# A change to a kernel

A Trainium2 kernel in Tile for eight cores. Each change is traced through the code before it is run; then its result is given, and at the end why.

## The inputs

From the reference program:

~~~python
D_MODEL = 2048
BATCH = 1
SEQ = 256
DEPTH = 1
D_MIX = D_MODEL
ATTN_WIDTH = D_MIX // 2
HGRN_WIDTH = D_MIX - ATTN_WIDTH
ATTN_HEAD_DIM = 128
N_ATTN_HEADS = ATTN_WIDTH // ATTN_HEAD_DIM
HGRN_HEAD_DIM = 128
N_HGRN_HEADS = HGRN_WIDTH // HGRN_HEAD_DIM
IN_COLS = 3 * ATTN_WIDTH + 4 * HGRN_WIDTH
MOBA_BLOCK = 256
MOBA_TOPK = 3
MOBA_Q_BLOCK = 64
HGRN_CHUNK = 64
N_GROUPS = 4
EXPERTS_PER_GROUP = 4
N_EXPERTS = N_GROUPS * EXPERTS_PER_GROUP
TOPK_IN_GROUP = 2
D_EXPERT = D_MODEL // 2
RMS_EPS = 1e-6
kernel_name = "hymba_moba_hgrn2_hmoe_block"
_drawn_inputs = setup_float32
def setup_float32(seed: int = 0) -> dict:
    key = jax.random.key(0)
    ks = jax.random.split(key, 16)
    f32 = jnp.float32
    def nrm(k, shape, scale):
        return jax.random.normal(k, shape, f32) * scale
    return {
        "x": nrm(ks[0], (BATCH, SEQ, D_MODEL), 1.0),
        "norm_mix_g": 1.0 + nrm(ks[1], (DEPTH, D_MODEL), 0.02),
        "w_in": nrm(ks[2], (DEPTH, D_MODEL, IN_COLS), D_MODEL ** -0.5),
        "hgrn_lb_logits": nrm(ks[3], (DEPTH + 1, HGRN_WIDTH), 0.5),
        "hgrn_out_norm_g": 1.0 + nrm(ks[4], (DEPTH, HGRN_HEAD_DIM), 0.02),
        "w_out": nrm(ks[5], (DEPTH, D_MIX, D_MODEL), D_MIX ** -0.5),
        "norm_ffn_g": 1.0 + nrm(ks[6], (DEPTH, D_MODEL), 0.02),
        "w_group_router": nrm(ks[7], (DEPTH, D_MODEL, N_GROUPS), D_MODEL ** -0.5),
        "b_group_router": nrm(ks[8], (DEPTH, N_GROUPS), 0.01),
        "w_expert_router": nrm(ks[9], (DEPTH, N_GROUPS, D_MODEL, EXPERTS_PER_GROUP), D_MODEL ** -0.5),
        "b_expert_router": nrm(ks[10], (DEPTH, N_GROUPS, EXPERTS_PER_GROUP), 0.01),
        "w_gate": nrm(ks[11], (DEPTH, N_EXPERTS, D_MODEL, D_EXPERT), D_MODEL ** -0.5),
        "w_up": nrm(ks[12], (DEPTH, N_EXPERTS, D_MODEL, D_EXPERT), D_MODEL ** -0.5),
        "w_down": nrm(ks[13], (DEPTH, N_EXPERTS, D_EXPERT, D_MODEL), D_EXPERT ** -0.5),
        "final_norm_g": 1.0 + nrm(ks[14], (D_MODEL,), 0.02),
    }
def setup_float32(seed=0):
    import zlib
    import numpy as np
    out = dict(_drawn_inputs(seed))
    spreads = {}
    factors = {'hgrn_out_norm_g': 3.393,
     'b_group_router': 6.41,
     'b_expert_router': 21.365,
     'final_norm_g': 7.759,
     'norm_ffn_g': 4.038}
    for name, (base, spread) in spreads.items():
        noise = np.random.default_rng([zlib.crc32(name.encode()), seed]).standard_normal(out[name].shape)
        drawn = base * np.exp(spread * noise) if base else spread * noise
        out[name] = __import__('jax').numpy.asarray(drawn.astype(out[name].dtype))
    for name, factor in factors.items():
        out[name] = (out[name] * factor).astype(out[name].dtype)
    return out
def setup_inputs():
    return {k: jnp.asarray(v).astype(jnp.bfloat16) for k, v in setup_float32(0).items()}
~~~

## The kernel

This version passes the check below.

~~~python
import numpy as np
from concourse import mybir, bass
BF = mybir.dt.bfloat16
F16 = mybir.dt.float16
F32 = mybir.dt.float32
U8 = mybir.dt.uint8
I32 = mybir.dt.int32
ALU = mybir.AluOpType
ACTF = mybir.ActivationFunctionType
AX = mybir.AxisListType
N_CORES = 8
T = 256
D = 2048
H = 128
EPS = 1e-6
KT = D // 128
FE = 1024
FT = FE // 128
CAP = 64
INFLIGHT = 4
NEG = -1e30
GROUPS = [list(range(N_CORES))]
def input_shard_spec():
    A = ("core_a", "core_b", "hbm")
    return {
        "w_gate": (None, A, None, None),
        "w_up": (None, A, None, None),
        "w_down": (None, A, None, None),
        "w_out": (None, None, A),
        "hgrn_lb_logits": (None, A),
        "w_group_router": (None, A, None),
        "w_expert_router": (None, None, A, None),
    }
def kernel(tc, ins, outs):
    nc = tc.nc
    vec, act, pool, pe, sp = nc.vector, nc.scalar, nc.gpsimd, nc.tensor, nc.sync
    pid_sp = sp.partition_id()
    pid_v = vec.partition_id()
    pid_pe = pe.partition_id()
    core = np.zeros((N_CORES, 128, 2), np.float32)
    for r in range(N_CORES):
        core[r, :, 0] = 2.0 ** (-(r + 1))
        core[r, :, 1] = 1.0 if r == 0 else 0.0
    dco = nc.inline_tensor(core, name="cstco")
    x_d = ins["x"][0].rearrange("(p n) d -> p n d", n=2)
    win_d = ins["w_in"][0].rearrange("(k p) c -> p k c", p=128)
    out_d = outs[0][0].rearrange("(p n) d -> p n d", n=2)
    NX = T - CAP
    ET = mybir.EngineType
    with (
        tc.manual_schedule(engines={ET.PE, ET.Activation, ET.DVE, ET.Pool, ET.SP}),
        tc.sbuf_pool(name="keep", bufs=1) as keep,
        tc.sbuf_pool(name="wgu", bufs=1) as wgu,
        tc.psum_pool(name="ps", bufs=8) as psp,
    ):
        def bank(shape, dt=F32):
            return psp.tile(shape, dt, tag="bank", name="bank")
        cco = keep.tile([128, 2], F32, name="cco")
        on = keep.tile([128, 128], BF, name="on")
        idb = keep.tile([128, 128], BF, name="idb")
        id16 = keep.tile([128, 128], F16, name="id16")
        id32 = keep.tile([128, 128], F32, name="id32")
        on32 = keep.tile([128, 128], F32, name="on32")
        us = keep.tile([128, 128], BF, name="us")
        iota = keep.tile([128, T], F16, name="iota")
        rev = keep.tile([128, 4], F32, name="rev")
        epsb = keep.tile([128, 1], F32, name="epsb")
        rv = keep.tile([1, 2048 + 128 + 20], BF, name="rv")
        gb = keep.tile([128, D], BF, name="gb")
        def rsqrt(dst, src):
            act.activation(dst, src, ACTF.Ln, bias=epsb[:, 0:1])
            act.activation(dst, dst, ACTF.Exp, scale=-0.5)
        wmoe = {}
        chain = []
        todo = []
        def sync_after(i, j, why):
            tc.add_manual_dep(
                i.ins, j.ins.name,
                mybir.DependencyInfo(mybir.DependencyClass.Sync, mybir.DependencyReason.DATA),
                reason=why,
            )
        def issue(n, after=None):
            for _ in range(min(n, len(todo))):
                mk, src = todo.pop(0)
                i = sp.dma_start(out=mk(), in_=src)
                chain.append(i)
                if len(chain) > INFLIGHT:
                    sync_after(i, chain[-1 - INFLIGHT], "bound the loads in flight")
                if after is not None:
                    sync_after(i, after, "leave the DMA engines to this send")
                    after = None
        def load_gu(nm, e, pl):
            src = ins[nm][0, e].rearrange("(k p) f -> p k f", p=128)
            for fp in range(4):
                for kh in range(2):
                    def mk(key=(nm, e, fp, kh), tag=f"{nm}{e}{fp}{kh}"):
                        wmoe[key] = pl.tile([128, 8, 256], BF, name=tag, tag=tag)
                        return wmoe[key][:]
                    todo.append((mk, src[:, 8 * kh:8 * kh + 8, 256 * fp:256 * fp + 256]))
        wz = keep.tile([128, 512], BF, name="wz")
        def warm(n, w=512):
            pw = bank([128, 512])
            for _ in range(n):
                pe.matmul(pw[:, 0:w], lhsT=on[:], rhs=wz[:, 0:w], start=True, stop=True)
        x1all = keep.tile([128, 8, 2, 256], BF, name="x1all")
        x1mine = keep.tile([128, 2, 256], BF, name="x1mine")
        lgmine = keep.tile([128, 2, 21], F32, name="lgmine")
        lgall = keep.tile([128, 8, 2, 21], F32, name="lgall")
        bias20 = keep.tile([128, 20], F32, name="bias20")
        g2T = keep.tile([128, KT], F32, name="g2T")
        with tc.sbuf_pool(name="ph1", bufs=1) as ph:
            wc = ph.tile([128, KT, 384], BF, name="wc", tag="wc")
            hT = ph.tile([128, KT, T], F16, name="hT", tag="hT")
            NL = 8
            kqt = ph.tile([128, 2, NL, T], F16, name="kqt")
            junk = ph.tile([128, 2, D], BF, name="junk", tag="jx")
            sdist = ph.tile([128, 2, T], F32, name="sdist")
            psnd = ph.tile([128, 8, T], F16, name="psnd", tag="psnd")
            prcv = ph.tile([128, 8 * T], F16, name="prcv")
            xt = ph.tile([128, 2, D], BF, name="xt")
            wa = ph.tile([128, KT, 256], BF, name="wa", tag="wa")
            wb = ph.tile([128, KT, 256], BF, name="wb", tag="wb")
            rows = ph.tile([16, 128], BF, name="rows")
            pool.dma_start(out=rows[0:16, :], in_=ins["norm_mix_g"][0].rearrange("(k p) -> k p", p=128))
            for c in range(4):
                (sp, act)[c % 2].dma_start(out=xt[:, :, c * 512:c * 512 + 512], in_=x_d[:, :, c * 512:c * 512 + 512])
            rows2 = ph.tile([18, 128], BF, name="rows2")
            act.dma_start(out=rows2[0:16, :], in_=ins["norm_ffn_g"][0].rearrange("(k p) -> k p", p=128))
            act.dma_start(out=rows2[16:18, :], in_=ins["hgrn_lb_logits"][:, :])
            act.preload_act_table_set("natural_log_exp_and_others")
            pid_a = act.partition_id()
            cb = pid_sp * 896
            for h in range(2):
                sp.dma_start(out=wa[:, 8 * h:8 * h + 8, :], in_=win_d[:, 8 * h:8 * h + 8, bass.ds(cb, 256)])
            sp.dma_start(out=wb[:], in_=win_d[:, :, bass.ds(cb + 256, 256)])
            for h in range(2):
                sp.dma_start(out=wc[:, 8 * h:8 * h + 8, :], in_=win_d[:, 8 * h:8 * h + 8, bass.ds(cb + 512, 384)])
            wsl = [wa[:, :, 0:128], wa[:, :, 128:256], wb[:, :, 0:128], wb[:, :, 128:256]] + [wc[:, :, i * 128:i * 128 + 128] for i in range(3)]
            sp.dma_start(out=cco[:], in_=dco[bass.ds(pid_sp, 1), :, :].rearrange("a p c -> (a p) c"))
            sp.dma_start(out=rv[0:1, 0:D], in_=ins["final_norm_g"][:].unsqueeze(0))
            sp.dma_start(out=rv[0:1, D:D + 128], in_=ins["hgrn_out_norm_g"][:, :])
            sp.dma_start(out=rv[0:1, D + 128:D + 132], in_=ins["b_group_router"][:, :])
            sp.dma_start(out=rv[0:1, D + 132:D + 148], in_=ins["b_expert_router"][0].rearrange("g e -> (g e)").unsqueeze(0))
            load_gu("w_gate", 0, wgu)
            load_gu("w_up", 0, wgu)
            load_gu("w_gate", 1, wgu)
            issue(5)
            blkA = tc.collective(replica_groups=GROUPS, shared_outs=[prcv[:]], sems=1)
            cc = blkA.__enter__()
            pool.memset(on[:], 1.0)
            pool.affine_select(idb[:], on[:], [[-1, 128]], ALU.is_equal, 0.0, base=0, channel_multiplier=1)
            pool.memset(epsb[:], EPS)
            pool.memset(wz[:], 0.0)
            pool.memset(on32[:], 1.0)
            pool.affine_select(id32[:], on32[:], [[-1, 128]], ALU.is_equal, 0.0, base=0, channel_multiplier=1)
            pool.tensor_copy(id16[:], id32[:])
            pool.memset(psnd[:], 0.0)
            pool.affine_select(us[:], on[:], [[1, 128]], ALU.is_gt, 0.0, base=0, channel_multiplier=-1)
            for i in range(4):
                pool.memset(rev[:, i:i + 1], 4.0 - i)
            pool.iota(iota[:], [[1, T]], base=0, channel_multiplier=0, allow_small_or_imprecise_dtypes=True)
            kt_, qt_ = kqt[:, 0], kqt[:, 1]
            pool.memset(kqt[:], 0.0)
            a16 = [ph.tile([128, 128], F16, name=f"a16{i}") for i in range(3)]
            ti = ph.tile([128, 2, 128], I32, name="ti")
            pool.iota(ti[:, 0, :], [[1, 128]], base=0, channel_multiplier=0)
            pool.iota(ti[:, 1, :], [[0, 128]], base=0, channel_multiplier=1)
            pool.iota(sdist[:], [[-128, 2], [1, T]], base=0, channel_multiplier=-1, allow_small_or_imprecise_dtypes=True)
            gl = ph.tile([128, 36], F32, name="gl")
            def norm_rows(src, c0, nr):
                pr = bank([128, 18], BF)
                pe.transpose(pr[:, 0:nr], src[0:nr, :], idb[0:nr, 0:nr])
                vec.tensor_copy(gl[:, c0:c0 + nr], pr[:, 0:nr])
            norm_rows(rows, 0, 16)
            for k in range(KT):
                pt = bank([128, 2, 128], BF)
                for n in range(2):
                    pe.transpose(pt[:, n, :], xt[:, n, k * 128:(k + 1) * 128], idb[:])
                dst = hT[:, k, :].rearrange("d (j n) -> d n j", n=2)
                if k % 2:
                    act.activation(dst, pt[:], ACTF.Copy, scale=gl[:, k:k + 1])
                else:
                    vec.tensor_scalar(dst, pt[:], gl[:, k:k + 1], None, ALU.mult)
            ssq = ph.tile([128, 2], F32, name="ssq")
            rstd = ph.tile([128, 2], F32, name="rstd")
            act.activation(junk[:, 0, :], xt[:, 0, :], ACTF.Square, scale=D ** -0.5, accum_out=ssq[:, 0:1])
            vec.scalar_tensor_tensor(junk[:, 1, :], xt[:, 1, :], 1.0 / D, xt[:, 1, :], ALU.mult, ALU.mult, accum_out=ssq[:, 1:2])
            rsqrt(rstd[:], ssq[:])
            dg = ph.tile([128, 2, 128], F32, name="dg")
            for n in range(2):
                vec.tensor_scalar(dg[:, n, :], id32[:], rstd[:, n:n + 1], None, ALU.mult)
            rstdB = ph.tile([128, T], F32, name="rstdB")
            norm_rows(rows2, 16, 18)
            lbt = ph.tile([128, 4], F32, name="lbt")
            vec.tensor_scalar(lbt[:, 0:1], gl[:, 32:33], gl[:, 33:34], None, ALU.subtract)
            vec.tensor_scalar(lbt[:, 0:1], lbt[:, 0:1], -80.0, 80.0, ALU.max, ALU.min)
            act.activation(lbt[:, 1:2], lbt[:, 0:1], ACTF.Exp, scale=-1.0)
            vec.tensor_scalar(lbt[:, 2:3], lbt[:, 1:2], 1.0, None, ALU.add)
            vec.reciprocal(lbt[:, 2:3], lbt[:, 2:3])
            vec.tensor_tensor(lbt[:, 3:4], lbt[:, 1:2], lbt[:, 2:3], ALU.mult)
            vec.tensor_copy(g2T[:], gl[:, 16:32])
            vec.tensor_tensor(ti[:, 0, :], ti[:, 0, :], ti[:, 1, :], ALU.bitwise_xor)
            lvl = ph.tile([128, 8, 128], U8, name="lvl")
            for lv in range(2, 9):
                vec.tensor_scalar(lvl[:, lv - 1, :], ti[:, 0, :], 256 >> lv, None, ALU.is_lt)
            pps = [bank([128, T]) for _ in range(7)]
            def proj(j, k0, k1):
                for k in range(k0, k1):
                    pe.matmul(pps[j][:], lhsT=wsl[j][:, k, :], rhs=hT[:, k, :], start=(k == 0), stop=(k == KT - 1))
            proj(0, 0, 8)
            proj(1, 0, 8)
            proj(0, 8, 16)
            proj(1, 8, 16)
            prb = bank([128, 2, 128])
            for n in range(2):
                pe.matmul(prb[:, n, :], lhsT=on32[:], rhs=dg[:, n, :], start=True, stop=True)
            vec.tensor_copy(rstdB[:].rearrange("d (j n) -> d n j", n=2), prb[:])
            pool.tensor_scalar(sdist[:], sdist[:], cco[:, 0:1], None, ALU.mult)
            pool.affine_select(sdist[:], sdist[:], [[128, 2], [-1, T]], ALU.is_ge, NEG, base=0, channel_multiplier=1)
            gnb = ph.tile([128, 148], F32, name="gnb")
            for j in range(7):
                if j >= 2:
                    proj(j, 0, 16)
                slot = (pid_v * -1 + (j + 8)) & 7
                ev = vec.tensor_tensor(psnd[:, bass.ds(slot, 1), :].rearrange("p a t -> p (a t)"), pps[j][:], rstdB[:], ALU.mult)
                if j == 4:
                    pgb = bank([128, 148])
                    pe.matmul(pgb[:], lhsT=on[0:1, :], rhs=rv[0:1, D:D + 148], start=True, stop=True)
                    act.activation(gnb[:], pgb[:], ACTF.Copy)
                    pool.tensor_copy(bias20[:], gnb[:, 128:148])
            (s0,) = cc.sems
            i0 = cc.remote_dma_broadcast_einops(prcv[:].rearrange("p (r f) -> p r f", r=8), psnd[:], remote_sem=s0, rearrange="R p S f -> S p R f")
            cc.wait_inc(s0, i0, acquire=[prcv[:]])
            blkA.__exit__(None, None, None)
            oall = ph.tile([128, 2, 8, T], F16, name="oall", tag="wb")
            blkB = tc.collective(replica_groups=GROUPS, shared_outs=[oall[:], x1all[:], lgall[:]], sems=4)
            cc = blkB.__enter__()
            wo = ph.tile([128, 2, 8, 256], BF, name="wo", tag="wa")
            wr = ph.tile([128, 5, 2, 4], BF, name="wr")
            g2o = ph.tile([128, 2], BF, name="g2o")
            todo[:0] = [((lambda a=a: wo[:, a, :, :]), ins["w_out"][0, a * 1024:(a + 1) * 1024].rearrange("(r p) c -> p r c", p=128)) for a in range(2)]
            issue(1, ev)
            sp.dma_start(out=wr[:, 0, :, :], in_=ins["w_group_router"][0].rearrange("(p j) e -> p j e", j=2))
            sp.dma_start(out=wr[:, 1:5, :, :], in_=ins["w_expert_router"][0].rearrange("g (p j) e -> p g j e", j=2))
            sp.dma_start(out=g2o[:], in_=ins["norm_ffn_g"][0][bass.ds(pid_sp * 256, 256)].rearrange("(p j) -> p j", j=2))
            issue(8)
            def got(t, pid, a=0, w=T):
                slot = ((pid + (t + 1)) >> 3).with_bounds(min_val=0, max_val=1) + t
                return prcv[:, bass.ds(slot * T + a, w)]
            wrf = ph.tile([128, 2, 20], F32, name="wrf")
            g2of = ph.tile([128, 2], F32, name="g2of")
            def f32t(nm):
                return ph.tile([128, T], F32, name=nm)
            fl = ph.tile([128, 8, T], F32, name="fl", tag="jx")
            ef, eq, l1, l2, l3, r1, kk, qq = (fl[:, i, :] for i in range(8))
            bc = f32t("bc")
            r2 = ph.tile([128, T], F32, name="r2", tag="r2")
            fc = ph.tile([128, 2, T], F16, name="fc")
            jks = ph.tile([128, 256], BF, name="jks")
            vec.tensor_scalar(fc[:, 0, :], got(4, pid_v), -80.0, None, ALU.max)
            vec.tensor_scalar(fc[:, 1, :], got(3, pid_v), -80.0, None, ALU.max)
            act.activation(ef, fc[:, 0, :], ACTF.Exp, scale=-1.0)
            act.activation(l2, ef, ACTF.Ln, bias=1.0)
            act.activation(l1, ef, ACTF.Ln, scale=lbt[:, 2:3], bias=1.0)
            act.activation(eq, fc[:, 1, :], ACTF.Exp, scale=-1.0)
            act.activation(l3, eq, ACTF.Ln, bias=1.0)
            act.activation(r1, l2, ACTF.Exp, scale=-1.0)
            act.activation(r2[:], l3, ACTF.Exp, scale=-1.0)
            sc = ph.tile([128, 2, T], F32, name="sc")
            mx = ph.tile([128, 2], F32, name="mx")
            sm = ph.tile([128, 2], F32, name="sm")
            pr16 = ph.tile([128, 2, T], F16, name="pr16")
            for n in range(2):
                w = 128 * (n + 1)
                pss = bank([128, T])
                pe.matmul(pss[:, 0:w], lhsT=got(0, pid_pe, n * 128, 128), rhs=got(1, pid_pe, 0, w), start=True, stop=True)
                vec.scalar_tensor_tensor(sc[:, n, 0:w], pss[:, 0:w], H ** -0.5, sdist[:, n, 0:w], ALU.mult, ALU.add)
            ptv = bank([128, 6, 128], F16)
            for n in range(2):
                pe.transpose(ptv[:, n, :], got(2, pid_pe, n * 128, 128), id16[:])
                pe.transpose(ptv[:, 2 + n, :], got(5, pid_pe, n * 128, 128), id16[:])
                pe.transpose(ptv[:, 4 + n, :], got(6, pid_pe, n * 128, 128), id16[:])
            vec.tensor_tensor_scan(bc[:], l1, l2, 0.0, ALU.add, ALU.subtract)
            k16 = ph.tile([128, T], F16, name="k16")
            q16 = ph.tile([128, T], F16, name="q16")
            LV = (1, 2, 3, 4, 5, 6, 7, 0)
            dd = ph.tile([128, NL, T], F32, name="dd", tag="wc")
            ee = ph.tile([128, NL, T], F32, name="ee", tag="hT")
            def hv(a, lv):
                return a.rearrange("p (k h j) -> p k h j", h=2, j=(T >> lv) // 2)
            def decay(i):
                lv = LV[i]
                hb = (T >> lv) // 2
                bv = hv(bc[:], lv)
                mid = bv[:, :, 0, hb - 1:hb].broadcast_to([128, bv.shape[1], hb])
                dv = hv(dd[:, i, :], lv)
                vec.tensor_tensor(dv[:, :, 1, :], bv[:, :, 1, :], mid, ALU.subtract)
                (vec if i % 4 == 0 else pool).tensor_tensor(dv[:, :, 0, :], mid, bv[:, :, 0, :], ALU.subtract)
                if i % 2:
                    act.activation(ee[:, i - 1:i + 1, :], dd[:, i - 1:i + 1, :], ACTF.Exp)
            def scaled(i):
                lv = LV[i]
                vec.tensor_tensor(hv(qt_[:, i, :], lv)[:, :, 1, :], hv(ee[:, i, :], lv)[:, :, 1, :], hv(qq, lv)[:, :, 1, :], ALU.mult)
                (vec if i % 4 == 0 else pool).tensor_tensor(hv(kt_[:, i, :], lv)[:, :, 0, :], hv(ee[:, i, :], lv)[:, :, 0, :], hv(kk, lv)[:, :, 0, :], ALU.mult)
            vv = ph.tile([128, 4, 128], F16, name="vv")
            va16, v16 = vv[:, 0:2, :], vv[:, 2:4, :]
            decay(0)
            decay(1)
            vec.scalar_tensor_tensor(kk, ef, lbt[:, 3:4], r1, ALU.mult, ALU.mult)
            vec.tensor_tensor(qq, got(3, pid_v), r2[:], ALU.mult)
            decay(2)
            decay(3)
            for n in range(2):
                w = 128 * (n + 1)
                vec.tensor_reduce(mx[:, n:n + 1], sc[:, n, 0:w], AX.X, ALU.max, negate=True)
                act.activation(sc[:, n, 0:w], sc[:, n, 0:w], ACTF.Exp, bias=mx[:, n:n + 1], accum_out=sm[:, n:n + 1])
            decay(4)
            decay(5)
            for i in range(4):
                scaled(i)
            decay(6)
            decay(7)
            act.activation(vv[:], ptv[:, 0:4, :], ACTF.Copy)
            act.activation(k16[:], kk, ACTF.Copy)
            act.activation(q16[:], qq, ACTF.Copy)
            for i in range(4, 8):
                scaled(i)
            def score(s):
                pa = bank([128, 2, 128])
                for i in range(2):
                    sl = slice(i * 128, i * 128 + 128)
                    if s == 7:
                        pe.matmul(pa[:, i, :], lhsT=k16[:, sl], rhs=q16[:, sl], start=True, stop=True)
                    else:
                        pe.matmul(pa[:, i, :], lhsT=kt_[:, s, sl], rhs=qt_[:, s, sl], start=True, stop=True)
                for i in range(2):
                    if s == 0:
                        act.activation(a16[i][:], pa[:, i, :], ACTF.Copy)
                    else:
                        vec.copy_predicated(a16[i][:], lvl[:, s, :], pa[:, i, :])
            for s in range(3):
                score(s)
            vec.reciprocal(sm[:], sm[:])
            for n in range(2):
                w = 128 * (n + 1)
                vec.tensor_scalar(pr16[:, n, 0:w], sc[:, n, 0:w], sm[:, n:n + 1], None, ALU.mult)
            ppt = bank([128, 3, 128], F16)
            pe.transpose(ppt[:, 0, :], pr16[:, 0, 0:128], id16[:])
            pe.transpose(ppt[:, 1, :], pr16[:, 1, 0:128], id16[:])
            pe.transpose(ppt[:, 2, :], pr16[:, 1, 128:256], id16[:])
            pT = ph.tile([128, 3, 128], F16, name="pT")
            act.activation(pT[:], ppt[:], ACTF.Copy)
            for s in range(3, 5):
                score(s)
                warm(1, 256)
            poa = bank([128, 2, 128])
            pe.matmul(poa[:, 0, :], lhsT=va16[:, 0, :], rhs=pT[:, 0, :], start=True, stop=True)
            pe.matmul(poa[:, 1, :], lhsT=va16[:, 0, :], rhs=pT[:, 1, :], start=True, stop=False)
            pe.matmul(poa[:, 1, :], lhsT=va16[:, 1, :], rhs=pT[:, 2, :], start=False, stop=True)
            oa = ph.tile([128, T], F16, name="oa")
            act.activation(oa[:], poa[:].rearrange("p n t -> p (n t)"), ACTF.Copy)
            s0, s1, s2, s3 = cc.sems
            i0 = cc.remote_dma_broadcast_einops(oall[:, 0, :, :], oa[:], remote_sem=s0, repeat="R p f -> S p R f")
            gc = ph.tile([128, 2, H], F32, name="gc", tag="r2")
            eg = ph.tile([128, 2, H], F32, name="eg")
            sg = ph.tile([128, 2, H], F32, name="sg")
            vec.tensor_scalar(gc[:], ptv[:, 4:6, :], -80.0, None, ALU.max)
            act.activation(eg[:], gc[:], ACTF.Exp, scale=-1.0)
            act.activation(eg[:], eg[:], ACTF.Ln, bias=1.0)
            act.activation(eg[:], eg[:], ACTF.Exp, scale=-1.0)
            vec.tensor_tensor(sg[:], ptv[:, 4:6, :], gnb[:, 0:128].unsqueeze(1).broadcast_to([128, 2, H]), ALU.mult)
            for s in range(5, 8):
                score(s)
                warm(1, 256)
            pc = bank([128, 128])
            pe.matmul(pc[:], lhsT=kt_[:, 7, 0:128], rhs=qt_[:, 7, 128:256], start=True, stop=True)
            act.activation(a16[2][:], pc[:], ACTF.Copy)
            por = bank([128, 2, H])
            pe.matmul(por[:, 0, :], lhsT=a16[0][:], rhs=v16[:, 0, :], start=True, stop=True)
            pe.matmul(por[:, 1, :], lhsT=a16[2][:], rhs=v16[:, 0, :], start=True, stop=False)
            pe.matmul(por[:, 1, :], lhsT=a16[1][:], rhs=v16[:, 1, :], start=False, stop=True)
            warm(4)
            vec.tensor_tensor(sg[:], sg[:], eg[:], ALU.mult)
            pool.tensor_copy(g2of[:], g2o[:])
            for j in range(2):
                pool.tensor_scalar(wrf[:, j, :].rearrange("p (a e) -> p a e", e=4), wr[:, :, j, :], g2of[:, j:j + 1], None, ALU.mult)
            ors = ph.tile([128, 2], F32, name="ors")
            on16 = ph.tile([128, 2, H], F16, name="on16")
            for n in range(2):
                act.activation(jks[:, 0:H], por[:, n, :], ACTF.Square, scale=H ** -0.5, accum_out=ors[:, n:n + 1])
            rsqrt(ors[:], ors[:])
            for n in range(2):
                vec.scalar_tensor_tensor(on16[:, n, :], por[:, n, :], ors[:, n:n + 1], sg[:, n, :], ALU.mult, ALU.mult)
            pot = bank([128, 2, 128], F16)
            for n in range(2):
                pe.transpose(pot[:, n, :], on16[:, n, :], id16[:])
            orr = ph.tile([128, T], F16, name="orr")
            ev = vec.tensor_copy(orr[:], pot[:].rearrange("p n t -> p (n t)"))
            i1 = cc.remote_dma_broadcast_einops(oall[:, 1, :, :], orr[:], remote_sem=s1, repeat="R p f -> S p R f")
            issue(2, ev)
            cc.wait_inc(s0, i0, acquire=[oall[:, 0, :, :]])
            cc.wait_inc(s1, i1, acquire=[oall[:, 1, :, :]])
            x1fT = ph.tile([128, 2, 2, 256], F32, name="x1fT", tag="psnd")
            x1f = x1fT[:, 0]
            x1T = x1fT[:, 1].rearrange("p n (j c) -> p n j c", j=2)
            x1p = [bank([128, 256]), bank([128, 256])]
            for a in range(2):
                for n in range(2):
                    for r in range(8):
                        lhs = oall[:, a, r, :].rearrange("p (j n) -> p n j", n=2)[:, n, :]
                        pe.matmul(x1p[n][:], lhsT=lhs, rhs=wo[:, a, r, :], start=(a == 0 and r == 0), stop=(a == 1 and r == 7))
            plg = bank([128, 2, 20])
            ptt = []
            for n in range(2):
                vec.tensor_tensor(x1f[:, n, :], x1p[n][:], xt[:, n, bass.ds(pid_v * 256, 256)], ALU.add)
                ptt.append(bank([128, 2, 128]))
                for j in range(2):
                    pe.transpose(ptt[n][:, j, :], x1f[:, n, :].rearrange("p (c j) -> p j c", j=2)[:, j, :], id32[:])
                act.activation(x1mine[:, n, :], x1f[:, n, :], ACTF.Copy)
            i2 = cc.remote_dma_broadcast_einops(x1all[:], x1mine[:], remote_sem=s2, repeat="R p n f -> S p R n f")
            for n in range(2):
                vec.tensor_copy(x1T[:, n, :, :], ptt[n][:])
                act.activation(jks[:], x1f[:, n, :], ACTF.Square, scale=D ** -0.5, accum_out=lgmine[:, n, 20:21])
                for j in range(2):
                    pe.matmul(plg[:, n, :], lhsT=x1T[:, n, j, :], rhs=wrf[:, j, :], start=(j == 0), stop=(j == 1))
            ev = vec.tensor_copy(lgmine[:, :, 0:20], plg[:])
            i3 = cc.remote_dma_broadcast_einops(lgall[:], lgmine[:], remote_sem=s3, repeat="R p n f -> S p R n f")
            issue(4, ev)
            cc.wait_inc(s2, i2, acquire=[x1all[:]])
            cc.wait_inc(s3, i3, acquire=[lgall[:]])
            blkB.__exit__(None, None, None)
        with tc.sbuf_pool(name="moe", bufs=1, reuse_waits="tile") as mp:
            warm(12)
            load_gu("w_up", 1, mp)
            CH = ((0, 512), (512, 512), (1024, 512), (1536, 256), (1792, 256))
            nfree = 0
            for c, (c0, cw) in enumerate(CH):
                nh = cw // 256
                fs = FT // nh
                for e in range(2):
                    src = ins["w_down"][0, e].rearrange("(k p) d -> p k d", p=128)
                    for h in range(nh):
                        pl, tg = wgu, ("w_gate0" if nfree < 8 else "w_up0") + f"{nfree % 8 // 2}{nfree % 2}"
                        nfree += 1
                        def mk(e=e, c=c, h=h, pl=pl, tg=tg, fs=fs, cw=cw):
                            w = pl.tile([128, fs, cw], BF, name=f"wd{e}{c}{h}", tag=tg)
                            for f in range(fs):
                                wmoe["w_down", e, c, h * fs + f] = w[:, f, :]
                            return w[:]
                        todo.append((mk, src[:, h * fs:(h + 1) * fs, c0:c0 + cw]))
            issue(len(todo))
            def mt(nm, *sh):
                return mp.tile([128, *sh], F32, name=nm)
            lgs = mt("lgs", 2, 21)
            vec.tensor_reduce(lgs[:], lgall[:].rearrange("p r n f -> p n f r"), AX.X, ALU.add)
            rs = mt("rs", 2)
            rsqrt(rs[:], lgs[:, :, 20])
            lg = mt("lg", 2, 20)
            for n in range(2):
                vec.scalar_tensor_tensor(lg[:, n, :], lgs[:, n, 0:20], rs[:, n:n + 1], bias20[:], ALU.mult, ALU.add)
            lge = lg[:, :, 4:20].rearrange("p n (g e) -> p n g e", e=4)
            lgg = lg[:, :, 0:4]
            rev4 = rev[:].unsqueeze(1).unsqueeze(1).broadcast_to([128, 2, 4, 4])
            rev2 = rev[:].unsqueeze(1).broadcast_to([128, 2, 4])
            def b4(a):
                return a.unsqueeze(3).broadcast_to([128, 2, 4, 4])
            def b2(a):
                return a.unsqueeze(2).broadcast_to([128, 2, 4])
            m1, n1, m2, n2 = (mt(nm, 2, 4) for nm in ("m1", "n1", "m2", "n2"))
            s1_, s2_, el2, c2 = (mt(nm, 2, 4, 4) for nm in ("s1_", "s2_", "el2", "c2"))
            gm, gn_ = mt("gm", 2), mt("gn_", 2)
            gs, ge = mt("gs", 2, 4), mt("ge", 2, 4)
            TT = vec.tensor_tensor
            vec.tensor_reduce(m1[:], lge, AX.X, ALU.max)
            vec.tensor_reduce(gm[:], lgg, AX.X, ALU.max)
            TT(s1_[:], lge, b4(m1[:]), ALU.is_equal)
            TT(gs[:], lgg, b2(gm[:]), ALU.is_equal)
            TT(s1_[:], s1_[:], rev4, ALU.mult)
            TT(gs[:], gs[:], rev2, ALU.mult)
            vec.tensor_reduce(n1[:], s1_[:], AX.X, ALU.max)
            vec.tensor_reduce(gn_[:], gs[:], AX.X, ALU.max)
            TT(s1_[:], s1_[:], b4(n1[:]), ALU.is_equal)
            TT(gs[:], gs[:], b2(gn_[:]), ALU.is_equal)
            vec.scalar_tensor_tensor(el2[:], s1_[:], NEG, lge, ALU.mult, ALU.add)
            TT(ge[:], lgg, b2(gm[:]), ALU.subtract)
            vec.tensor_reduce(m2[:], el2[:], AX.X, ALU.max)
            TT(s2_[:], el2[:], b4(m2[:]), ALU.is_equal)
            e2 = mt("e2", 2, 4)
            TT(e2[:], m2[:], m1[:], ALU.subtract)
            TT(s2_[:], s2_[:], rev4, ALU.mult)
            act.activation(ge[:], ge[:], ACTF.Exp)
            act.activation(e2[:], e2[:], ACTF.Exp)
            vec.tensor_reduce(n2[:], s2_[:], AX.X, ALU.max)
            TT(s2_[:], s2_[:], b4(n2[:]), ALU.is_equal)
            TT(c2[:], s1_[:], s2_[:], ALU.add)
            def own(a):
                return a[:].rearrange("p n g e -> p n (g e)")[:, :, bass.ds(pid_v * 2, 2)]
            def ownb(a):
                return a[:, :, bass.ds((pid_v >> 1).with_bounds(min_val=0, max_val=3), 1)].broadcast_to([128, 2, 2])
            selb = mp.tile([128, 6], BF, name="selb")
            vec.memset(selb[:, 0:2], 0.0)
            TT(selb[:, 2:6].rearrange("p (n e) -> p n e", e=2), own(c2), ownb(gs), ALU.mult)
            ppos = bank([128, 4])
            pe.matmul(ppos[:], lhsT=us[:], rhs=selb[:, 2:6], start=True, stop=False)
            pe.matmul(ppos[:], lhsT=on[:], rhs=selb[:, 0:4], start=False, stop=True)
            pcnt = bank([128, 2])
            pe.matmul(pcnt[:], lhsT=on[:], rhs=selb[:, 2:4], start=True, stop=False)
            pe.matmul(pcnt[:], lhsT=on[:], rhs=selb[:, 4:6], start=False, stop=True)
            posm = mt("posm", 4)
            vec.tensor_scalar(posm[:], selb[:, 2:6], -1000.0, 1000.0, ALU.mult, ALU.add)
            TT(posm[:], posm[:], ppos[:], ALU.add)
            oh = mp.tile([128, 4, CAP], F16, name="oh")
            pgm = mp.tile([128, 2, 128], F16, name="pgm")
            pcm = mp.tile([128, 2, 128], F16, name="pcm")
            TT(oh[:], iota[:, 0:CAP].unsqueeze(1).broadcast_to([128, 4, CAP]), posm[:].unsqueeze(2).broadcast_to([128, 4, CAP]), ALU.is_equal)
            for n in range(2):
                vec.tensor_scalar(pgm[:, n, :], oh[:, 2 * n:2 * n + 2, :].rearrange("p a s -> p (a s)"), rs[:, n:n + 1], None, ALU.mult)
            hg = mp.tile([128, KT, 128], F16, name="hg", tag="hg")
            for k4 in range(KT // 4):
                pgt = bank([128, 4, 128])
                for kk_ in range(4):
                    k = k4 * 4 + kk_
                    r, hf = k // 2, k % 2
                    for n in range(2):
                        pe.matmul(pgt[:, kk_, :], lhsT=x1all[:, r, n, hf * 128:hf * 128 + 128], rhs=pgm[:, n, :], start=(n == 0), stop=(n == 1))
                for kk_ in range(4):
                    k = k4 * 4 + kk_
                    if k % 2:
                        act.activation(hg[:, k, :], pgt[:, kk_, :], ACTF.Copy, scale=g2T[:, k:k + 1])
                    else:
                        vec.tensor_scalar(hg[:, k, :], pgt[:, kk_, :], g2T[:, k:k + 1], None, ALU.mult)
            gw = mt("gw", 2)
            vec.tensor_reduce(gw[:], ge[:], AX.X, ALU.add)
            w1, w2 = mt("w1", 2, 4), mt("w2", 2, 4)
            vec.scalar_tensor_tensor(w1[:], e2[:], 1.0, b2(gw[:]), ALU.add, ALU.mult)
            vec.reciprocal(w1[:], w1[:])
            TT(w2[:], e2[:], w1[:], ALU.mult)
            ocmb, oc2 = mt("ocmb", 2, 2), mt("oc2", 2, 2)
            TT(ocmb[:], own(s1_), ownb(w1), ALU.mult)
            TT(oc2[:], own(s2_), ownb(w2), ALU.mult)
            TT(ocmb[:], ocmb[:], oc2[:], ALU.add)
            TT(ocmb[:], ocmb[:], ownb(gs), ALU.mult)
            for n in range(2):
                TT(pcm[:, n, :].rearrange("p (e s) -> p e s", e=2), oh[:, 2 * n:2 * n + 2, :], ocmb[:, n, :].unsqueeze(2).broadcast_to([128, 2, CAP]), ALU.mult)
            base = mp.tile([128, 2, D], BF, name="base", tag="base")
            for n in range(2):
                act.activation(base[:, n, :].rearrange("p (r c) -> p r c", r=8), x1all[:, :, n, :], ACTF.Copy, scale=cco[:, 1:2])
            cnti = mp.tile([128, 3], I32, name="cnti")
            vec.tensor_copy(cnti[:, 0:2], pcnt[:])
            vec.tensor_tensor(cnti[:, 2:3], cnti[:, 0:1], cnti[:, 1:2], ALU.max)
            hid = mp.tile([128, 2, FT, CAP], BF, name="hid")
            for e in range(2):
                gu = []
                for nm in ("w_gate", "w_up"):
                    pgu = bank([128, FT, CAP])
                    for f in range(FT):
                        for k in range(KT):
                            pe.matmul(pgu[:, f, :], lhsT=wmoe[nm, e, f // 2, k // 8][:, k % 8, f % 2 * 128:f % 2 * 128 + 128], rhs=hg[:, k, e * CAP:(e + 1) * CAP],
                                      start=(k == 0), stop=(k == KT - 1))
                    gu.append(pgu)
                    if e == 0 and nm == "w_gate":
                        pct = bank([128, 2, 128], F16)
                        for n in range(2):
                            pe.transpose(pct[:, n, :], pcm[:, n, :], id16[:])
                        cT = mp.tile([128, 2, 128], F16, name="cT")
                        vec.tensor_copy(cT[:], pct[:])
                    if nm == "w_gate":
                        sl_ = mp.tile([128, FT, CAP], F32, name="silu", tag="silu")
                        vec.tensor_scalar(sl_[:], pgu[:], -80.0, None, ALU.max)
                        act.activation(sl_[:], sl_[:], ACTF.Exp, scale=-1.0)
                        act.activation(sl_[:], sl_[:], ACTF.Ln, bias=1.0)
                        act.activation(sl_[:], sl_[:], ACTF.Exp, scale=-1.0)
                        vec.tensor_tensor(sl_[:], pgu[:], sl_[:], ALU.mult)
                if e == 0:
                    for i in range(4):
                        pgb = bank([128, 512])
                        pe.matmul(pgb[:], lhsT=on[0:1, :], rhs=rv[0:1, i * 512:(i + 1) * 512], start=True, stop=True)
                        act.activation(gb[:, i * 512:(i + 1) * 512], pgb[:], ACTF.Copy)
                vec.tensor_tensor(hid[:, e], sl_[:], gu[1][:], ALU.mult)
            def overflow(op):
                for e in range(2):
                    pgx = op.tile([128, 2, NX], F16, name="pgx", tag="pgx")
                    pcx = op.tile([128, 2, NX], F16, name="pcx", tag="pcx")
                    for n in range(2):
                        i = 2 * n + e
                        vec.tensor_scalar(pgx[:, n, :], iota[:, CAP:T], posm[:, i:i + 1], rs[:, n:n + 1], ALU.is_equal, ALU.mult)
                        vec.tensor_scalar(pcx[:, n, :], iota[:, CAP:T], posm[:, i:i + 1], ocmb[:, n, e:e + 1], ALU.is_equal, ALU.mult)
                    hgx = op.tile([128, KT, NX], F16, name="hgx", tag="hgx")
                    for k in range(KT):
                        pgt = bank([128, NX])
                        for n in range(2):
                            pe.matmul(pgt[:], lhsT=x1all[:, k // 2, n, k % 2 * 128:k % 2 * 128 + 128], rhs=pgx[:, n, :], start=(n == 0), stop=(n == 1))
                        vec.tensor_scalar(hgx[:, k, :], pgt[:], g2T[:, k:k + 1], None, ALU.mult)
                    pcT = op.tile([128, 2, 2, 128], F16, name="pcT", tag="pcT")
                    pa = bank([128, 2, 128], F16)
                    pb = bank([64, 2, 128], F16)
                    for n in range(2):
                        pe.transpose(pa[:, n, :], pcx[:, n, 0:128], id16[:])
                        pe.transpose(pb[:, n, :], pcx[:, n, 128:NX], id16[:])
                    vec.tensor_copy(pcT[:, 0], pa[:])
                    vec.tensor_copy(pcT[0:64, 1], pb[:])
                    hidx = op.tile([128, FT, NX], BF, name="hidx", tag="hidx")
                    for f in range(FT):
                        ps = []
                        for nm in ("w_gate", "w_up"):
                            w = op.tile([128, KT, 128], BF, name="wx", tag="x" + nm)
                            pool.dma_start(out=w[:], in_=ins[nm][0, e].rearrange("(k p) f -> p k f", p=128)[:, :, f * 128:f * 128 + 128])
                            p = bank([128, NX])
                            for k in range(KT):
                                pe.matmul(p[:], lhsT=w[:, k, :], rhs=hgx[:, k, :], start=(k == 0), stop=(k == KT - 1))
                            ps.append(p)
                        t = op.tile([128, NX], F32, name="tx", tag="tx")
                        vec.tensor_scalar(t[:], ps[0][:], -80.0, None, ALU.max)
                        act.activation(t[:], t[:], ACTF.Exp, scale=-1.0)
                        act.activation(t[:], t[:], ACTF.Ln, bias=1.0)
                        act.activation(t[:], t[:], ACTF.Exp, scale=-1.0)
                        vec.tensor_tensor(t[:], ps[0][:], t[:], ALU.mult)
                        vec.tensor_tensor(hidx[:, f, :], ps[1][:], t[:], ALU.mult)
                    for c in range(8):
                        cs = slice(c * 256, c * 256 + 256)
                        w = op.tile([128, FT, 256], BF, name="wx", tag="xw_down")
                        pool.dma_start(out=w[:], in_=ins["w_down"][0, e].rearrange("(k p) d -> p k d", p=128)[:, :, cs])
                        yx = op.tile([128, 2, 256], BF, name="yx", tag="yx")
                        for h, m in ((0, 128), (1, 64)):
                            py = bank([m, 256])
                            for f in range(FT):
                                pe.matmul(py[:], lhsT=hidx[:, f, h * 128:h * 128 + m], rhs=w[:, f, :], start=(f == 0), stop=(f == FT - 1))
                            vec.tensor_copy(yx[0:m, h, :], py[:])
                        for n in range(2):
                            po = bank([128, 256])
                            pe.matmul(po[:], lhsT=pcT[:, 0, n, :], rhs=yx[:, 0, :], start=True, stop=False)
                            pe.matmul(po[:], lhsT=pcT[0:64, 1, n, :], rhs=yx[0:64, 1, :], start=False, stop=True)
                            vec.tensor_tensor(base[:, n, cs], base[:, n, cs], po[:], ALU.add)
            cnt = nc.values_load(cnti[0:1, 2:3], min_val=0, max_val=T, skip_runtime_bounds_check_because="a count of the 256 tokens")
            with tc.If(cnt > CAP):
                with tc.sbuf_pool(name="ovf", bufs=1) as op:
                    overflow(op)
            tp_ = tc.sbuf_pool(name="tail", bufs=1, reuse_waits="tile")
            tp = tp_.__enter__()
            def tt(nm, *sh):
                return tp.tile([128, *sh], F32, name=nm)
            NCH = len(CH)
            selm = tp.tile([128, 16], BF, name="selm")
            selw = tt("selw", 16)
            vec.tensor_reduce(selw[:], idb[:].rearrange("p (r a) -> p a r", a=16), AX.X, ALU.add)
            vec.tensor_copy(selm[:], selw[:])
            snd = [tp.tile([128, 2, cw], BF, name=f"snd{c}") for c, (c0, cw) in enumerate(CH)]
            rcv = [tp.tile([128, 2, cw], BF, name=f"rcv{c}") for c, (c0, cw) in enumerate(CH)]
            own_ = [tp.tile([16, 2, cw], BF, name=f"own{c}", tag=f"own{c % 2}") for c, (c0, cw) in enumerate(CH)]
            fin = [tp.tile([128, 2, cw], BF, name=f"fin{c}") for c, (c0, cw) in enumerate(CH)]
            ssf = tt("ssf", 2, NCH)
            jk = tp.tile([128, 512], F32, name="jk")
            jl = tp.tile([128, 512], BF, name="jl")
            cc2 = tc.collective(replica_groups=GROUPS, shared_outs=[t[:] for t in rcv + fin], sems=2 * NCH)
            cc = cc2.__enter__()
            sa, sg_ = cc.sems[:NCH], cc.sems[NCH:]
            prs = {}
            def reduce_mm(c):
                c0, cw = CH[c]
                prs[c] = [bank([16, cw]), bank([16, cw])]
                for n in range(2):
                    pe.matmul(prs[c][n][:], lhsT=selm[:], rhs=rcv[c][:, n, :], start=True, stop=True)
            def reduce_send(c):
                vec.tensor_copy(own_[c][:, 0, :], prs[c][0][:])
                act.activation(own_[c][:, 1, :], prs[c][1][:], ACTF.Copy)
                i0 = cc.remote_dma_broadcast_einops(fin[c][:], own_[c][:], remote_sem=sg_[c], repeat="R a n f -> S (R a) n f")
                cc.wait_inc(sg_[c], i0, acquire=[fin[c][:]])
            def sumsq_chunk(c):
                c0, cw = CH[c]
                act.activation(jk[:, 0:cw], fin[c][:, 0, :], ACTF.Square, scale=D ** -0.5, accum_out=ssf[:, 0, c:c + 1])
                vec.scalar_tensor_tensor(jl[:, 0:cw], fin[c][:, 1, :], 1.0 / D, fin[c][:, 1, :], ALU.mult, ALU.mult, accum_out=ssf[:, 1, c:c + 1])
                vec.tensor_tensor(fin[c][:], fin[c][:], gb[:, c0:c0 + cw].unsqueeze(1).broadcast_to([128, 2, cw]), ALU.mult)
            pys = {}
            def down(c, e):
                c0, cw = CH[c]
                if e == 0:
                    pys[c] = bank([128, cw])
                for f in range(FT):
                    pe.matmul(pys[c][e * 64:(e + 1) * 64, :], lhsT=hid[:, e, f, :], rhs=wmoe["w_down", e, c, f],
                              start=(f == 0), stop=(f == FT - 1))
            yvs = {}
            def evac(c):
                c0, cw = CH[c]
                yvs[c] = tp.tile([128, cw], BF, name="yv", tag=f"yv{c % 2}")
                hw = cw // 2
                act.activation(yvs[c][:, 0:hw], pys[c][:, 0:hw], ACTF.Copy)
                vec.tensor_copy(yvs[c][:, hw:cw], pys[c][:, hw:cw])
            def send(c):
                c0, cw = CH[c]
                for n in range(2):
                    po = bank([128, cw])
                    pe.matmul(po[:], lhsT=idb[:], rhs=base[:, n, c0:c0 + cw], start=True, stop=False)
                    pe.matmul(po[:], lhsT=cT[:, n, :], rhs=yvs[c][:], start=False, stop=True)
                    if n:
                        act.activation(snd[c][:, n, :], po[:], ACTF.Copy)
                    else:
                        vec.tensor_copy(snd[c][:, n, :], po[:])
                i0 = cc.remote_dma_broadcast_einops(rcv[c][:], snd[c][:], remote_sem=sa[c], rearrange="R (S a) n f -> S (R a) n f")
                cc.wait_inc(sa[c], i0, acquire=[rcv[c][:]])
            for c in range(5):
                down(c, 0)
                down(c, 1)
                evac(c)
                if c >= 2:
                    reduce_mm(c - 2)
                send(c)
                if c >= 2:
                    reduce_send(c - 2)
                if c == 4:
                    sumsq_chunk(0)
            reduce_mm(3)
            reduce_send(3)
            sumsq_chunk(1)
            reduce_mm(4)
            reduce_send(4)
            sumsq_chunk(2)
            sumsq_chunk(3)
            sumsq_chunk(4)
            cc2.__exit__(None, None, None)
            tot = tt("tot", 2)
            vec.tensor_reduce(tot[:], ssf[:], AX.X, ALU.add)
            rsqrt(tot[:], tot[:])
            res = mp.tile([128, 2, D], BF, name="res", tag="base")
            for n in range(2):
                for c, (c0, cw) in enumerate(CH):
                    if c < 2 + n:
                        vec.tensor_scalar(res[:, n, c0:c0 + cw], fin[c][:, n, :], tot[:, n:n + 1], None, ALU.mult)
                    else:
                        act.activation(res[:, n, c0:c0 + cw], fin[c][:, n, :], ACTF.Copy, scale=tot[:, n:n + 1])
                    if c in (1, 4):
                        h = c // 4 * 1024
                        sp.dma_start(out=out_d[:, n, h:h + 1024], in_=res[:, n, h:h + 1024])
            tp_.__exit__(None, None, None)
~~~

## The check

Each version is built for the chip and then run in the instruction-level simulator with its race detector on. The run must end, and the outputs must be finite and agree with the reference within bounds. A version can fail by a data race, a semaphore race, a deadlock, NaN or inf, wrong values, a read of memory that it has not written, or a refusal by the build. The simulator fills memory that was never written with NaN and refuses most reads of bytes that still belong to an earlier tile. Tile gives a tile its slot at its first write; tiles of one tag take their slots in the order in which the code first writes them, while other ready work may be reordered; a deadlock over slots is found when the kernel is built. The race detector takes semaphore waits and drains, with what follows from them, as order. Queue order serves between TensorE's matmuls and transposes, except in the row-tile case below; on another engine it does not order a compute instruction's write after an earlier compute instruction's read, whatever the distance. It also counts as data races, when nothing orders them, two engines on one PSUM bank and 32-partition quadrant, reads included; two matmuls from different row tiles of one tiling mode into one bank and quadrant; and two Pool instructions in which different Q7 cores both read or both write the same 16 partitions, the cores being counted from each operand's start partition. A wait on an engine's compute instruction covers its earlier compute instructions. Most reads of SBUF or PSUM bytes last written under another tensor's name are refused, padding included.

## Change 1, to the kernel above

~~~diff
--- before.py
+++ after.py
@@ -646,11 +646,10 @@
             vec.tensor_copy(selm[:], selw[:])
             snd = [tp.tile([128, 2, cw], BF, name=f"snd{c}") for c, (c0, cw) in enumerate(CH)]
             rcv = [tp.tile([128, 2, cw], BF, name=f"rcv{c}") for c, (c0, cw) in enumerate(CH)]
-            own_ = [tp.tile([16, 2, cw], BF, name=f"own{c}", tag=f"own{c % 2}") for c, (c0, cw) in enumerate(CH)]
-            fin = [tp.tile([128, 2, cw], BF, name=f"fin{c}") for c, (c0, cw) in enumerate(CH)]
-            ssf = tt("ssf", 2, NCH)
-            jk = tp.tile([128, 512], F32, name="jk")
-            jl = tp.tile([128, 512], BF, name="jl")
+            own_ = [tp.tile([16, 2, cw + 2], BF, name=f"own{c}", tag=f"own{c % 2}") for c, (c0, cw) in enumerate(CH)]
+            fin = [tp.tile([128, 2, cw + 2], BF, name=f"fin{c}") for c, (c0, cw) in enumerate(CH)]
+            ssf = tt("ssf", 2)
+            jk = tp.tile([16, 512], BF, name="jk")
             cc2 = tc.collective(replica_groups=GROUPS, shared_outs=[t[:] for t in rcv + fin], sems=2 * NCH)
             cc = cc2.__enter__()
             sa, sg_ = cc.sems[:NCH], cc.sems[NCH:]
@@ -661,15 +660,19 @@
                 for n in range(2):
                     pe.matmul(prs[c][n][:], lhsT=selm[:], rhs=rcv[c][:, n, :], start=True, stop=True)
             def reduce_send(c):
-                vec.tensor_copy(own_[c][:, 0, :], prs[c][0][:])
-                act.activation(own_[c][:, 1, :], prs[c][1][:], ACTF.Copy)
+                c0, cw = CH[c]
+                for n in range(2):
+                    vec.tensor_tensor(own_[c][:, n, 0:cw], prs[c][n][:], gb[0:16, c0:c0 + cw], ALU.mult)
+                    act.activation(jk[:, 0:cw], prs[c][n][:], ACTF.Square, scale=D ** -0.5, accum_out=own_[c][:, n, cw:cw + 2].bitcast(F32))
                 i0 = cc.remote_dma_broadcast_einops(fin[c][:], own_[c][:], remote_sem=sg_[c], repeat="R a n f -> S (R a) n f")
                 cc.wait_inc(sg_[c], i0, acquire=[fin[c][:]])
-            def sumsq_chunk(c):
-                c0, cw = CH[c]
-                act.activation(jk[:, 0:cw], fin[c][:, 0, :], ACTF.Square, scale=D ** -0.5, accum_out=ssf[:, 0, c:c + 1])
-                vec.scalar_tensor_tensor(jl[:, 0:cw], fin[c][:, 1, :], 1.0 / D, fin[c][:, 1, :], ALU.mult, ALU.mult, accum_out=ssf[:, 1, c:c + 1])
-                vec.tensor_tensor(fin[c][:], fin[c][:], gb[:, c0:c0 + cw].unsqueeze(1).broadcast_to([128, 2, cw]), ALU.mult)
+            def sumsq(c):
+                cw = CH[c][1]
+                part = fin[c][:, :, cw:cw + 2].bitcast(F32).rearrange("p n a -> p (n a)")
+                if c == 0:
+                    vec.tensor_copy(ssf[:], part)
+                else:
+                    vec.tensor_tensor(ssf[:], ssf[:], part, ALU.add)
             pys = {}
             def down(c, e):
                 c0, cw = CH[c]
@@ -706,28 +709,23 @@
                 send(c)
                 if c >= 2:
                     reduce_send(c - 2)
-                if c == 4:
-                    sumsq_chunk(0)
             reduce_mm(3)
             reduce_send(3)
-            sumsq_chunk(1)
             reduce_mm(4)
             reduce_send(4)
-            sumsq_chunk(2)
-            sumsq_chunk(3)
-            sumsq_chunk(4)
+            for c in range(5):
+                sumsq(c)
             cc2.__exit__(None, None, None)
             tot = tt("tot", 2)
-            vec.tensor_reduce(tot[:], ssf[:], AX.X, ALU.add)
-            rsqrt(tot[:], tot[:])
+            rsqrt(tot[:], ssf[:])
             res = mp.tile([128, 2, D], BF, name="res", tag="base")
             for n in range(2):
                 for c, (c0, cw) in enumerate(CH):
-                    if c < 2 + n:
-                        vec.tensor_scalar(res[:, n, c0:c0 + cw], fin[c][:, n, :], tot[:, n:n + 1], None, ALU.mult)
+                    if c < 3:
+                        vec.tensor_scalar(res[:, n, c0:c0 + cw], fin[c][:, n, 0:cw], tot[:, n:n + 1], None, ALU.mult)
                     else:
-                        act.activation(res[:, n, c0:c0 + cw], fin[c][:, n, :], ACTF.Copy, scale=tot[:, n:n + 1])
-                    if c in (1, 4):
-                        h = c // 4 * 1024
-                        sp.dma_start(out=out_d[:, n, h:h + 1024], in_=res[:, n, h:h + 1024])
+                        act.activation(res[:, n, c0:c0 + cw], fin[c][:, n, 0:cw], ACTF.Copy, scale=tot[:, n:n + 1])
+                    if (n, c) in ((0, 0), (0, 4), (1, 1), (1, 4)):
+                        h0, h1 = {(0, 0): (0, 512), (0, 4): (512, D), (1, 1): (0, 1024), (1, 4): (1024, D)}[n, c]
+                        sp.dma_start(out=out_d[:, n, h0:h1], in_=res[:, n, h0:h1])
             tp_.__exit__(None, None, None)
~~~

### Trace

1. The diff, hunk by hunk.
 - `own_` and `fin` grow from `cw` to `cw + 2` BF columns, keeping tags `own{c % 2}` and the names `fin{c}`. `ssf` shrinks to [128, 2] F32, `jk` becomes [16, 512] BF, and `jl` goes.
 - `reduce_send` now has VectorE multiply each `prs[c][n]` by `gb[0:16, ...]`. ScalarE squares the same bank with an `accum_out` into the last two columns of `own_`, viewed as F32.
 - `sumsq_chunk` is replaced by `sumsq`, which adds the F32 tails of `fin[c]` into `ssf`.
 - The three early `sumsq_chunk` calls go; one loop runs after `reduce_send(4)`.
 - The `tensor_reduce` goes, and `rsqrt(tot[:], ssf[:])` reads `ssf` directly.
 - The `res` loop reads `fin[c][:, n, 0:cw]`, splits at `c < 3`, and stores four different ranges.

2. Sizes and alignment. For c=0 `cw` is 512, so a row of `own_` is 2*514 BF, or 2056 bytes. The F32 tail for n=0 starts at byte 1024, and for n=1 at 1028+1024 = 2052; both are multiples of 4. For c=3 `cw` is 256 and a plane is 516 bytes, giving tails at 512 and 1028, also multiples of 4. The Trainium skill (SBUF) requires an operand to start at a multiple of its element size, and this holds for all five chunks. In F32 units the plane step is 257 or 129, a whole number, so the bitcast loses nothing.

3. Space. `fin` adds 8 bytes per partition for each of five tiles, and each `own` slot adds 8. `jk` drops from 2048 to 1024 bytes, `jl` takes away 1024, and `ssf` falls from 40 to 8 bytes. The pool becomes smaller.

4. Is a PSUM bank met by two engines? `vec.tensor_tensor(own_[c][:, n, 0:cw], prs[c][n][:], ...)` and `act.activation(jk[:, 0:cw], prs[c][n][:], ...)` both read one bank and one quadrant. On the chip that is a collision even for reads, and the detector counts it. Tile tracks accesses by bank and serializes any same-bank pair of two engines within a tensor; `prs[c][n]` is one tensor, so the second read waits for the first. For n=0 ScalarE follows VectorE. VectorE may then go on to n=1, which is another bank. No conflict is left unordered.

5. Could this serialization make a cycle? VectorE's queue is mul n0, mul n1; ScalarE's is square n0, square n1. ScalarE waits on VectorE only, and both wait on PE's `reduce_mm`. Number the bank tiles from the tail loop: pys0, two po; pys1, two po; pys2 is tile 6, prs0 is 7 and 8, po 9 and 10; pys3 is 11, prs1 is 12 and 13, po 14 and 15. With eight slots, tile 15 can need the slot of tile 7. Tile 7 is released by `reduce_send(0)`, issued at c=2 and dependent on no later PE work. The last trips, `reduce_mm(3)`, `reduce_send(3)`, `reduce_mm(4)`, `reduce_send(4)`, alternate without a backward wait. No cycle forms.

6. Operand rules. The multiply has one PSUM input and one SBUF input, `gb[0:16]`, at partition 0. VectorE allows one tensor input from PSUM, and the single SBUF input rules out a quadrant mismatch. ScalarE reads PSUM and writes `jk` in SBUF, with an F32 accumulator output of shape [16, 1]. Accumulation stays in F32; only the discarded `jk` is BF.

7. Who writes `gb` first? `act.activation(gb[:, i * 512:(i + 1) * 512], pgb[:], ACTF.Copy)` for i = 0..3 at e == 0 fills all 2048 columns on 128 partitions before any `reduce_send`. Each partition holds the same gain row, so rows 0..15 serve any token.

8. Is every byte of `own_` written before the send? For each n, columns 0:cw come from VectorE and cw:cw+2 from ScalarE, so the whole [16, 2, cw+2] is covered under its own name. At c=2 the slot of `own0` is reused; its first write needs the release of the earlier tile, whose last reader is the c=0 send, waited on through `sg_[0]`. At c=4 the tile is narrower, and the send names only its 258 columns. The send comes after both writers in the code, so Tile makes it depend on both.

9. `jk` is rewritten by ScalarE on every trip and read by nobody, so no write follows a read there.

10. Do the values agree? `rcv` row (R a) summed by `selm` gives token row a of the owning core. The accumulator holds the sum of (x * D**-0.5)**2 over that chunk's `cw` columns. The broadcast "R a n f -> S (R a) n f" carries the tail with the row to partition R*16+a of `fin`. `sumsq` copies at c=0 and adds for c=1..4, so `ssf` covers 512+512+512+256+256 = 2048 columns, the full mean square. `rsqrt` takes Ln with the epsilon bias, then Exp with -0.5. The gain was already applied in `own_` and does not enter the square, as the norm requires. Rounding is no coarser than before: the gain now multiplies the F32 sum.

11. Does the F32 tail survive travelling as BF? `own_` and `fin` have the same dtype, so the DMA casts nothing and bytes move unchanged. The low half of an F32 value, read as BF, can look like a NaN: its eight exponent bits are all ones in about one value in 256, and there are 8*16*2*5 = 1280 values. No compute instruction reads the tail as BF: `sumsq` uses the F32 view, and the `res` loop uses `0:cw`. Only a finiteness test applied to DMA bytes could object; the Trainium skill does not say, and the printed lines show none.

12. The view `.rearrange("p n a -> p (n a)")` merges n with step 257 and a of count 1. A dimension of count 1 imposes no step, so the merge is expressible as [128, 2]; the builder's code for it is not printed.

13. Reads of `fin`. `cc.wait_inc(sg_[c], i0, acquire=[fin[c][:]])` precedes every `sumsq(c)`, because the loop begins after `reduce_send(4)`. Semaphores remain one per chunk, `sa` and `sg_`, five each out of `2 * NCH`. The removed blocks held no waits, and the removed in-place write of `fin` means `res` reads only received bytes.

14. The stores. At (0,0) columns 0:512 have been written; at (0,4) 512:2048; at (1,1) 0:1024; at (1,4) 1024:2048. Each range is complete when its store is issued, and the two planes are covered exactly once. Ranges that mix VectorE (c < 3) and ScalarE make the store wait on two engines, which Tile derives from the writes to `res`.

15. Weighing. No certain fault is found. The riskiest new access is the shared read of `prs[c][n]` by two engines, closed by Tile's bank ordering within that one tensor. After it comes the F32 tail inside a BF transfer, closed by the equal dtypes of `fin[c][:]` and `own_[c][:]` and the F32 view in `sumsq`. What remains is builder behaviour around the bitcast view and a possible finiteness test on copied bytes. The forecast is a pass.

Verdict before the run: it passes the check (chance of passing: 80 in 100).

### Result

The version produced NaN or inf.

~~~text
concourse.bass_interp.WorkerFailure: Worker process crashed during simulation: 4 (exit code 1)
Worker 4 raised bass_rust.NonfiniteError: own1_2892 has 1 nan elements, 0.006079766536964981%
~~~

## Trying a fix

Step 11 found this: own1 is 16*2*514 = 16448 BF elements, and one NaN is 0.00608 percent. Likely the send's finiteness test read half of an F32 sum from `accum_out=own_[c][:, n, cw:cw + 2].bitcast(F32)` as BF. The repair tried here makes the tails finite BF numbers.

~~~diff
--- before.py
+++ after.py
@@ -650,4 +650,6 @@
             fin = [tp.tile([128, 2, cw + 2], BF, name=f"fin{c}") for c, (c0, cw) in enumerate(CH)]
             ssf = tt("ssf", 2)
+            ssp = tt("ssp", 2)
+            sqo = tp.tile([16, NCH, 2], F32, name="sqo")
             jk = tp.tile([16, 512], BF, name="jk")
             cc2 = tc.collective(replica_groups=GROUPS, shared_outs=[t[:] for t in rcv + fin], sems=2 * NCH)
@@ -664,14 +666,16 @@
                 for n in range(2):
                     vec.tensor_tensor(own_[c][:, n, 0:cw], prs[c][n][:], gb[0:16, c0:c0 + cw], ALU.mult)
-                    act.activation(jk[:, 0:cw], prs[c][n][:], ACTF.Square, scale=D ** -0.5, accum_out=own_[c][:, n, cw:cw + 2].bitcast(F32))
+                    act.activation(jk[:, 0:cw], prs[c][n][:], ACTF.Square, scale=D ** -0.5, accum_out=sqo[:, c, n:n + 1])
+                sq = sqo[:, c, :].unsqueeze(2)
+                vec.tensor_copy(own_[c][:, :, cw:cw + 1], sq)
+                vec.tensor_tensor(own_[c][:, :, cw + 1:cw + 2], sq, own_[c][:, :, cw:cw + 1], ALU.subtract)
                 i0 = cc.remote_dma_broadcast_einops(fin[c][:], own_[c][:], remote_sem=sg_[c], repeat="R a n f -> S (R a) n f")
                 cc.wait_inc(sg_[c], i0, acquire=[fin[c][:]])
             def sumsq(c):
                 cw = CH[c][1]
-                part = fin[c][:, :, cw:cw + 2].bitcast(F32).rearrange("p n a -> p (n a)")
-                if c == 0:
-                    vec.tensor_copy(ssf[:], part)
-                else:
-                    vec.tensor_tensor(ssf[:], ssf[:], part, ALU.add)
+                part = ssp if c else ssf
+                vec.tensor_reduce(part[:], fin[c][:, :, cw:cw + 2], AX.X, ALU.add)
+                if c:
+                    vec.tensor_tensor(ssf[:], ssf[:], ssp[:], ALU.add)
             pys = {}
             def down(c, e):
~~~

Each sum now travels as a rounded BF value and its BF remainder, both finite, and their F32 sum restores it to about sixteen bits. `sqo` and `ssp` add 48 bytes of payload per partition, less than `jk` and `jl` gave up. All columns sent are still written. The new risk is the builder's handling of the one-column views; a fault after the first sends could also still be hidden. A pass is likely. Chance of passing: 86 in 100.

The patched version passed the check.

The pass confirms that a BF pair in the tail removes the non-finite values and that the one-column views build; the patched version was not run on a chip. It is a cure: the bytes sent change and are finite BF numbers. It gives up the exact F32 sums for about sixteen bits, and adds VectorE instructions to each chunk. The hunks were not tested singly.

## Why change 1 failed

Only the low 16 bits of the F32 sum are at risk: they are arbitrary mantissa bits, and when the eight in the BF exponent position are all ones, the half word is a NaN, or an inf if the remaining seven are zero.

The rule is read from the message and the repair together: data sent from a tile declared BF through a BF operand is judged as BF, whatever view wrote it. Whether the tile's declared dtype or the operand's decides, the runs do not separate; here both are BF. The original kernel was protected because `own_` held only true BF numbers.

On a chip (not run) only the checker objects: both tiles share one dtype, so by the Trainium skill's DMA page nothing is cast, and `sumsq` in the failing version reads the tail as F32.

The trace in hindsight. Step 11 reached the cause and then dropped it. It had one value in 256 and 1280 values, from which about five expected hits follow, then wrote "Only a finiteness test applied to DMA bytes could object" and "the printed lines show none". The check lists NaN or inf among the ways in which a version fails, so this deserved to be the forecast. Step 15 ranked it below the shared read of `prs[c][n]`, a read that the patched version keeps.

Step 8 is also wrong in its reason: `sg_[0]` does not guard the reuse of the `own0` slot. `cc.wait_inc(sg_[c], i0, acquire=[fin[c][:]])` holds later accesses of `fin[c]`, not those of the `own0` slot; the slot's release depends on the local accesses of `own_[0]`, the send among them. Step 13 stands: the loop comes after `reduce_send(4)` in the code, so each `sumsq(c)` is a later access of `fin[c]`, which the acquire holds.

Step 1 miscounts: only two `sumsq_chunk` calls, for chunks 0 and 1, stood before `reduce_send(4)`, and all five calls go. The slip does not bear on the result.

To carry over. When a change packs F32 bits into columns of a tile declared BF, count how many half words can form a BF NaN or inf and expect the checker to judge them as BF when the tile is sent through a BF operand, even if no compute instruction reads those columns as BF.
